# A change to a kernel

A Trainium2 kernel in raw Bass for eight cores. Each change is traced through the code before it is run; then its result is given, and at the end why.

## The inputs

From the reference program:

~~~python
D_MODEL = 1024
BATCH = 8
SEQ = 2048
DEPTH = 2
DEC_BATCH = 128
DEC_SEQ = 4
PAST_LEN = 16384
N_MIXERS = 2
N_RET_LAYERS = (DEPTH + 1) // 2
N_REC_LAYERS = DEPTH // 2
RET_HEADS = 4
RET_DK = D_MODEL // RET_HEADS
RET_DV = 2 * D_MODEL // RET_HEADS
RET_QK = RET_HEADS * RET_DK
RET_VDIM = RET_HEADS * RET_DV
RET_CHUNK = 128
ROPE_BASE = 10000.0
D_RNN = 1280
LRU_BLOCKS = 8
LRU_BS = D_RNN // LRU_BLOCKS
CONV_W = 4
LRU_C = 8.0
D_FF = 2816
ALPHA = (2.0 * DEPTH) ** 0.25
BETA = (8.0 * DEPTH) ** -0.25
LN_EPS = 1e-5
GN_EPS = 1e-6
def setup_inputs(seed: int = 0) -> dict:
    key = jax.random.key(seed)
    ks = jax.random.split(key, 32)
    f32 = jnp.float32
    nrm = lambda k, shape, s: jax.random.normal(k, shape, f32) * s
    u = jax.random.uniform(ks[24], (N_REC_LAYERS, D_RNN), f32, 0.9, 0.999)
    a0 = u ** (1.0 / LRU_C)
    return {
        'x_prompt': nrm(ks[0], (BATCH, SEQ, D_MODEL), 1.0),
        'x_sample': nrm(ks[1], (DEC_BATCH, DEC_SEQ, D_MODEL), 1.0),
        'state_ret': nrm(ks[2], (N_RET_LAYERS, DEC_BATCH, RET_HEADS, RET_DK, RET_DV), 0.5),
        'state_conv': nrm(ks[3], (N_REC_LAYERS, DEC_BATCH, CONV_W - 1, D_RNN), 1.0),
        'state_lru': nrm(ks[4], (N_REC_LAYERS, DEC_BATCH, D_RNN), 0.5),
        'ln_g': 1.0 + nrm(ks[5], (DEPTH, 3, D_MODEL), 0.02),
        'ln_b': nrm(ks[6], (DEPTH, 3, D_MODEL), 0.02),
        'ffn1_w_in': nrm(ks[7], (DEPTH, D_MODEL, 2 * D_FF), D_MODEL ** -0.5),
        'ffn1_w_out': nrm(ks[8], (DEPTH, D_FF, D_MODEL), BETA * D_FF ** -0.5),
        'ffn2_w_in': nrm(ks[9], (DEPTH, D_MODEL, 2 * D_FF), D_MODEL ** -0.5),
        'ffn2_w_out': nrm(ks[10], (DEPTH, D_FF, D_MODEL), BETA * D_FF ** -0.5),
        'ret_w_in': nrm(ks[11], (N_RET_LAYERS, D_MODEL, 2 * RET_QK + 2 * RET_VDIM), D_MODEL ** -0.5),
        'ret_gn_g': 1.0 + nrm(ks[12], (N_RET_LAYERS, RET_VDIM), 0.02),
        'ret_w_out': nrm(ks[13], (N_RET_LAYERS, RET_VDIM, D_MODEL), BETA * RET_VDIM ** -0.5),
        'rec_w_in': nrm(ks[14], (N_REC_LAYERS, D_MODEL, 2 * D_RNN), D_MODEL ** -0.5),
        'rec_conv_w': nrm(ks[15], (N_REC_LAYERS, CONV_W, D_RNN), CONV_W ** -0.5),
        'rec_conv_b': nrm(ks[16], (N_REC_LAYERS, D_RNN), 0.02),
        'rec_w_a': nrm(ks[17], (N_REC_LAYERS, LRU_BLOCKS, LRU_BS, LRU_BS), LRU_BS ** -0.5),
        'rec_b_a': nrm(ks[18], (N_REC_LAYERS, D_RNN), 0.02),
        'rec_w_i': nrm(ks[19], (N_REC_LAYERS, LRU_BLOCKS, LRU_BS, LRU_BS), LRU_BS ** -0.5),
        'rec_b_i': nrm(ks[20], (N_REC_LAYERS, D_RNN), 0.02),
        'rec_lam': jnp.log(a0) - jnp.log1p(-a0),
        'rec_w_out': nrm(ks[21], (N_REC_LAYERS, D_RNN, D_MODEL), BETA * D_RNN ** -0.5),
    }
~~~

## The kernel

This version passes the check below. Parts that the changes do not touch are left out, as marked.

~~~python
import math
from collections import deque
from contextlib import ExitStack
import numpy as np
import concourse.bass as bass
import concourse.mybir as mybir
from concourse.bass_utils import run_bass_kernel_spmd
F32 = mybir.dt.float32
BF16 = mybir.dt.bfloat16
AF = mybir.ActivationFunctionType
ALU = mybir.AluOpType
NCORES = 8
# ... lines 13 to 16 left out
DEC_T = 4
NSAMP = DEC_B // NCORES
NG = 2
PG = SEQ // NG
SG = NSAMP // NG
SCOL = SG * DEC_T
T = PG + SCOL
CN = 512
# ... lines 25 to 28 left out
RC = 10
# ... lines 30 to 46 left out
REG_C = 26880
# ... lines 48 to 52 left out
class Buf:
    __slots__ = ("name", "w", "r", "dsem", "wt", "rt", "we")
    def __init__(self, name):
        self.name = name
        self.w = None
        self.r = {}
        self.dsem = None
        self.wt = 0.0
        self.rt = 0.0
        self.we = None
class FW:
# ... lines 64 to 127 left out
    def dma(self, eng, out, in_, buf, write, is_output=False):
# ... lines 129 to 132 left out
        if buf.dsem is None:
            if buf.name not in self.named:
                self.named[buf.name] = self.new_dsem(buf.name)
            buf.dsem = self.named[buf.name]
        d = buf.dsem
# ... lines 138 to 140 left out
        if write:
            buf.w = tok
            buf.r = {}
        else:
            buf.r["dma" + str(id(d))] = tok
# ... lines 146 to 150 left out
    def replay(self, block):
# ... lines 152 to 159 left out
        @block.sync
        def _(e):
            run("sync", e)
        @block.scalar
        def _(e):
            run("act", e)
        @block.vector
        def _(e):
            run("dve", e)
        @block.gpsimd
        def _(e):
            run("pool", e)
        @block.tensor
# ... lines 173 to 177 left out
        self.on = False
class Pool:
    def __init__(self, name, items):
        self.name = name
        self.free = list(items)
    def put(self, it):
        self.free.append(it)
# ... lines 185 to 188 left out
class Dma:
    __slots__ = ("eng", "out", "in_", "buf", "write", "kb", "is_output")
    def __init__(self, eng, out, in_, buf, write, kb, is_output=False):
        self.eng, self.out, self.in_, self.buf, self.write, self.kb, self.is_output = eng, out, in_, buf, write, kb, is_output
# ... lines 193 to 205 left out
class Sched:
# ... lines 207 to 213 left out
    def spawn(self, gen, prio):
        s = Strand(gen, prio, self.seq)
        self.seq += 1
        self.strands.append(s)
        self.advance(s, None)
# ... lines 219 to 224 left out
    def start(self, r):
# ... lines 226 to 242 left out
        b = r.buf
        return max(t, (max(b.wt, b.rt) if r.write else b.wt) + HOP)
    def emit(self, r, t):
# ... lines 246 to 261 left out
        fw.dma(r.eng, r.out, r.in_, r.buf, r.write, r.is_output)
# ... lines 263 to 266 left out
        if r.write:
            r.buf.wt = done
            r.buf.we = "dma"
            r.buf.rt = 0.0
        else:
            r.buf.rt = max(r.buf.rt, done)
    def run(self):
        while self.strands:
            moved = True
            while moved:
                moved = False
                for s in sorted(self.strands, key=lambda s: (s.prio() if callable(s.prio) else s.prio, s.seq)):
                    r = s.req
                    if isinstance(r, Pool):
# ... lines 281 to 307 left out
            if best is None:
                if self.strands:
                    raise RuntimeError("stuck: " + "; ".join(f"{s.gen.__name__}:{s.req.name if isinstance(s.req, Pool) else s.req}" for s in self.strands))
# ... lines 311 to 314 left out
class Region:
# ... lines 316 to 340 left out
    def buf(self, name, dsem=None):
        b = Buf(name)
        b.r = dict(self.legacy)
        b.rt = self.lt
        b.dsem = dsem
        self.bufs.append(b)
        return b
    def alloc(self, shape_free, dtype):
        esz = 4 if dtype == F32 else 2
        n = int(np.prod(shape_free))
        nb = (n * esz + 31) // 32 * 32
        assert self.off + nb <= self.nbytes, f"region overflow {self.off}+{nb}>{self.nbytes}"
        a = self.ap[:, self.off // 4:(self.off + nb) // 4]
        self.off += nb
        if dtype != F32:
            a = a.bitcast(dtype)
        a = a[:, 0:n]
        if len(shape_free) == 2:
            a = a.rearrange("p (a b) -> p a b", a=shape_free[0])
        elif len(shape_free) == 3:
            a = a.rearrange("p (a b c) -> p a b c", a=shape_free[0], b=shape_free[1])
        return a
# ... lines 363 to 369 left out
CT_LAY, CT_W = _layout([("tri", 512), ("ksc", 16), ("kdec", 16), ("geps", 16), ("triS", 32), ("kscS", 4), ("kdecS", 4),
                        ("gepsS", 4), ("colmask", SG * 32), ("rowmask", SG), ("lneps", 1), ("quarter", 1), ("one", 1),
# ... lines 372 to 375 left out
def build_ctab():
    c = np.zeros((128, CT_W), np.float64)
    def put(name, a, rows=128):
        o, w = CT_LAY[name]
        c[0:rows, o:o + w] = a
# ... lines 381 to 394 left out
    bb, tt = m32 // 4, m32 % 4
    put("triS", ((tt[None, :] >= tt[:, None]) & (bb[None, :] == bb[:, None])).astype(np.float64), rows=32)
    put("kscS", np.stack([np.exp(-LGAM[h] * (tt + 1.0)) / 16.0 for h in range(HEADS)], 1), rows=32)
    put("kdecS", np.stack([np.exp(LGAM[h] * (3.0 - tt)) / 16.0 for h in range(HEADS)], 1), rows=32)
    put("gepsS", np.stack([GN_EPS * np.exp(-2.0 * LGAM[h] * (tt + 1.0)) for h in range(HEADS)], 1), rows=32)
    o, _ = CT_LAY["colmask"]
    for b in range(SG):
        c[:, o + b * 32:o + (b + 1) * 32] = (bb == b).astype(np.float64)[None, :]
    put("rowmask", (bb[:, None] == np.arange(SG)[None, :]).astype(np.float64), rows=32)
# ... lines 404 to 411 left out
def build_rot():
# ... lines 413 to 415 left out
    for g in range(NG):
        pos = np.concatenate([np.arange(g * PG, (g + 1) * PG), np.tile(PAST + np.arange(DEC_T), SG)]).astype(np.float32)
# ... lines 418 to 421 left out
def rec_gate_kcs():
    res = []
    for fo in range(5):
        lo, hi = fo * 128, fo * 128 + 127
# ... lines 426 to 430 left out
GATE_TILES = [(fo, kc) for fo in range(5) for kc in GATE_KCS[fo]]
REC_PAIRS = [(0, 1), (2, 3), (4,), (5, 6), (7, 8), (9,)]
def item_list():
    items = []
    def ffn(nm, l):
        items.extend((f"{nm}in{l}", j, 2048) for j in range(FJ))
        items.extend((f"{nm}out{l}", j, 2048) for j in range(11))
    ffn("f1", 0)
    for h in range(HEADS):
        items.extend(("ret", h * 8 + j, 2048) for j in range(8))
    ffn("f2", 0)
# ... lines 442 to 449 stand in the diff
ITEMS = item_list()
def fm(v, nchunk):
    return np.ascontiguousarray(v.reshape(nchunk, 128).T)
def tiles_of(W, nk, noc):
    t = W.reshape(nk, 128, noc, 128).transpose(2, 0, 1, 3).reshape(noc * nk, 128, 128)
    return t.reshape(-1, 16, 128, 128).transpose(0, 2, 1, 3).reshape(-1, 128, 2048)
def kc_cols(W):
    return W.reshape(KC, 128, W.shape[1]).transpose(1, 0, 2).reshape(128, KC * W.shape[1])
def prep_shared(inp):
    f = lambda a: np.ascontiguousarray(np.asarray(a, dtype=np.float32))
# ... lines 460 to 478 left out
    for nm, base in (("recg", 0), ("recx", D_RNN)):
        out = np.zeros((6, 128, 2048), np.float32)
        for k, pr in enumerate(REC_PAIRS):
            for n, F in enumerate(pr):
                out[k, :, n * 1024:(n + 1) * 1024] = kc_cols(W[:, base + F * 128:base + (F + 1) * 128])
        src[nm] = out
    out = np.zeros((4, 128, 2048), np.float32)
    for a, key in enumerate(("rec_w_a", "rec_w_i")):
        Wb = f(inp[key][0])
        for hf in range(2):
            dense = np.zeros((640, 640), np.float32)
            for nl in range(4):
                dense[nl * 160:(nl + 1) * 160, nl * 160:(nl + 1) * 160] = Wb[hf * 4 + nl]
            for n, (fo, kc) in enumerate(GATE_TILES):
                out[hf * 2 + a, :, n * 128:(n + 1) * 128] = dense[kc * 128:(kc + 1) * 128, fo * 128:(fo + 1) * 128]
    src["recgate"] = out
    src["recout"] = tiles_of(f(inp["rec_w_out"][0]), RC, 8)
    sh["wts"] = np.stack([src[nm][k] for nm, k, _ in ITEMS])
    pt = np.zeros((128, PT_W), np.float32)
    def put(name, a):
        o, w = PT_LAY[name]
        pt[:, o:o + w] = a
# ... lines 501 to 503 left out
    cw = f(inp["rec_conv_w"][0])
    put("conv_w", np.concatenate([fm(cw[j], RC) for j in range(4)], 1))
    put("conv_b", fm(f(inp["rec_conv_b"][0]), RC))
    put("b_a", fm(f(inp["rec_b_a"][0]), RC))
    put("b_i", fm(f(inp["rec_b_i"][0]), RC))
    put("lam", fm(f(inp["rec_lam"][0]), RC))
# ... lines 510 to 513 left out
def prep_core(inp, c):
    f = lambda a: np.asarray(a, dtype=np.float32)
    xp = f(inp["x_prompt"][c])
    xs = f(inp["x_sample"][c * NSAMP:(c + 1) * NSAMP]).reshape(NSAMP * DEC_T, D)
    xall = np.concatenate([xp, xs], axis=0)
    d = {"xT": np.ascontiguousarray(xall.reshape(SEQ + NSAMP * DEC_T, KC, 128).transpose(2, 1, 0))}
    d["sret"] = np.ascontiguousarray(f(inp["state_ret"][0, c * NSAMP:(c + 1) * NSAMP]))
    sc = f(inp["state_conv"][0, c * NSAMP:(c + 1) * NSAMP])
    d["sconvT"] = np.ascontiguousarray(sc.reshape(NG, SG, 3, RC, 128).transpose(0, 4, 3, 1, 2))
    sl = f(inp["state_lru"][0, c * NSAMP:(c + 1) * NSAMP])
    d["slruT"] = np.ascontiguousarray(sl.reshape(NG, SG, RC, 128).transpose(0, 3, 2, 1))
    return d
def build_program():
    nc = bass.Bass("TRN2", target_bir_lowering=False)
    NTOK = SEQ + NSAMP * DEC_T
    def din(name, shape):
        return nc.dram_tensor(name, list(shape), F32, kind="ExternalInput").ap()
    def dout(name, shape):
        return nc.dram_tensor(name, list(shape), F32, kind="ExternalOutput").ap()
    xT_d = din("xT", [128, KC, NTOK])
    sret_d = din("sret", [NSAMP, HEADS, DK, DV])
    sconv_d = din("sconvT", [NG, 128, RC, SG, 3])
    slru_d = din("slruT", [NG, 128, RC, SG])
# ... lines 537 to 543 left out
    convp_d = dout("convT_p", [128, RC, 3])
    convs_d = dout("convT_s", [NG, 128, RC, SG, 3])
    lrup_d = dout("lruT_p", [128, RC])
    lrus_d = dout("lruT_s", [NG, 128, RC, SG])
    st = ExitStack()
    with st:
        fw = FW(nc, st)
        sc = Sched(fw)
        def sb(name, shape, dt):
            return st.enter_context(nc.sbuf_tensor("s_" + name, list(shape), dt))
        xa_t = sb("xa", [128, KC, T], F32)
        xb_t = sb("xb", [128, KC, T], BF16)
        ring_t = [sb(f"wb{i}", [128, 2048], BF16) for i in range(RING)]
        s32_t = sb("s32", [128, HEADS, 2, DV], F32)
        ctab_t = sb("ctab", [128, CT_W], F32)
        ptab_t = sb("ptab", [128, PT_W], F32)
        pder_t = sb("pder", [128, 96 + 40], F32)
        ident_t = sb("ident", [128, 128], BF16)
        ones_t = sb("ones", [128, 128], BF16)
# ... lines 563 to 568 stand in the diff
        zqS_t = sb("zqS", [128, KC, SCOL], BF16)
        lnS_t = sb("lnS", [128, 2, SCOL], F32)
        tS_t = sb("tS", [128, KC, SCOL], F32)
        regA_t = sb("regA", [128, REG_A // 4], F32)
        regB_t = sb("regB", [128, REG_B // 4], F32)
        regC_t = sb("regC", [128, REG_C // 4], F32)
        ps_t = [st.enter_context(nc.psum_tensor(f"ps{i}", [128, 512], F32)) for i in range(8)]
        regs = [Region(regA_t[:], REG_A), Region(regB_t[:], REG_B)]
        regC = Region(regC_t[:], REG_C)
        PS = Pool("ps", [(ps_t[i], Buf(f"ps{i}")) for i in range(8)])
        FP = Pool("fp", [(fp_t[i], Buf(f"fp{i}")) for i in range(NFP)])
        ZQ = Pool("zq", [(zq_t[i], Buf(f"zq{i}")) for i in range(NZQ)])
        SA = Pool("sa", [(sa_t[i], Buf(f"sa{i}")) for i in range(4)])
        xa_b = [[Buf(f"xa{c}_{k}") for k in range(KC)] for c in range(2)] + [Buf("xaS")]
        xb_b = [[Buf(f"xb{c}_{k}") for k in range(KC)] for c in range(2)] + [Buf("xbS")]
        ring_b = [Buf(f"wb{i}") for i in range(RING)]
        s32_b = [[Buf(f"s32_{h}_{f}") for f in range(2)] for h in range(HEADS)]
        ctab_b, ptab_b, pder_b = Buf("ctab"), Buf("ptab"), Buf("pder")
        ident_b, ones_b, onesf_b = Buf("ident"), Buf("ones"), Buf("onesf")
        hc_b = [Buf(f"hc{i}") for i in range(RC)]
        cc_b = [Buf(f"cc{i}") for i in range(RC)]
        zqS_b, lnS_b, tS_b = Buf("zqS"), Buf("lnS"), Buf("tS")
# ... lines 591 to 623 left out
        def act(out, in_, func, reads, writes, bias=None, scale=None):
            def fn(e):
                kw = {}
                if bias is not None:
                    kw["bias"] = bias
                if scale is not None:
                    kw["scale"] = scale
                return e.activation(out=out, in_=in_, func=func, **kw)
            return Op("act", fn, tuple(reads), tuple(writes), 0.2 + width(out) * 0.00085 + (0.1 if scale is not None else 0), TAB.get(func))
        def tt(eng, out, a, b, op, reads, writes):
            n = width(out)
            cost = 0.15 + n * 0.00105 if eng == "dve" else 0.2 + n * 0.0022
            return Op(eng, lambda e: e.tensor_tensor(out=out, in0=a, in1=b, op=op), tuple(reads), tuple(writes), cost)
        def stt(eng, out, a, s, b, op0, op1, reads, writes):
            n = width(out)
            cost = 0.15 + n * 0.00105 if eng == "dve" else 0.2 + n * 0.0022
            return Op(eng, lambda e: e.scalar_tensor_tensor(out=out, in0=a, scalar=s, in1=b, op0=op0, op1=op1),
                      tuple(reads), tuple(writes), cost)
        def ts(eng, out, a, s1, s2, op0, op1, reads, writes):
            n = width(out)
            cost = 0.1 + n * 0.0009 if eng == "dve" else 0.2 + n * 0.0012
            def fn(e):
                if op1 is None:
                    return e.tensor_scalar(out=out, in0=a, scalar1=s1, scalar2=None, op0=op0)
                return e.tensor_scalar(out=out, in0=a, scalar1=s1, scalar2=s2, op0=op0, op1=op1)
            return Op(eng, fn, tuple(reads), tuple(writes), cost)
        def cp(eng, out, a, reads, writes):
            n = width(out)
            cost = 0.1 + n * 0.0009 if eng == "dve" else 0.15 + n * 0.0009
            return Op(eng, lambda e: e.tensor_copy(out=out, in_=a), tuple(reads), tuple(writes), cost)
        def mset(eng, out, val, writes):
            return Op(eng, lambda e: e.memset(out, val), (), tuple(writes), 0.1 + width(out) * 0.0005)
        MUL, ADD, SUB = ALU.mult, ALU.add, ALU.subtract
        def init():
            yield Dma("sync", ptab_t[:], ptab_d[:, :], ptab_b, True, 100)
            yield Dma("sync", ctab_t[:], ctab_d[:, :], ctab_b, True, 500)
            yield mset("dve", ones_t[:], 1.0 / D, (ones_b,))
            yield mset("dve", onesf_t[:], 1.0 / D, (onesf_b,))
            for h in range(HEADS):
                for f in range(2):
                    yield mset("pool", s32_t[:, h, f, :], 0.0, (s32_b[h][f],))
            for i in range(RC):
                yield mset("pool", hc_t[:, i:i + 1], 0.0, (hc_b[i],))
                yield mset("pool", cc_t[:, i, :], 0.0, (cc_b[i],))
            yield ts("dve", pder_t[:, 0:96], ptab_t[:, 0:96], ALPHA, None, MUL, None, (ptab_b,), (pder_b,))
            yield cp("dve", ident_t[:], CT("ident"), (ctab_b,), (ident_b,))
            yield act(PD(96, 106), PT("lam", 0, 10), AF.Exp, (ptab_b,), (pder_b,), scale=-1.0)
            yield act(PD(96, 106), PD(96, 106), AF.Ln, (pder_b, ctab_b), (pder_b,), bias=CT("one"), scale=1.0)
            yield ts("dve", PD(96, 106), PD(96, 106), -0.5 * LRU_C, None, MUL, None, (pder_b,), (pder_b,))
            yield ts("dve", PD(106, 116), PT("b_a", 0, 10), 0.5, None, MUL, None, (ptab_b,), (pder_b,))
            yield ts("dve", PD(116, 126), PT("b_i", 0, 10), 0.5, None, MUL, None, (ptab_b,), (pder_b,))
# ... lines 675 to 708 left out
        def xcols(g, ci):
            return g * PG + ci * CN if ci < 2 else SEQ + g * SCOL
        def loadx(th, g, kc, exb, exa):
# ... lines 712 to 715 left out
            if kc % 2:
                yield cp("pool", xb_t[:, kc, c0:c0 + CN], xs, (xa_b[ci][kc],), (xb_b[ci][kc],))
            else:
                yield act(xb_t[:, kc, c0:c0 + CN], xs, AF.Copy, (xa_b[ci][kc],), (xb_b[ci][kc],))
            exb[kc].on = True
            yield ts("dve", xs, xs, ALPHA, None, MUL, None, (xa_b[ci][kc],), (xa_b[ci][kc],))
            exa[kc].on = True
        def loadxS(g, exb, exa):
            xs = xa_t[:, :, PG:T]
            o = xcols(g, 2)
            yield Dma("sync", xs, xT_d[:, :, o:o + SCOL], xa_b[2], True, 128)
            yield act(xb_t[:, :, PG:T], xs, AF.Copy, (xa_b[2],), (xb_b[2],))
            exb.on = True
            yield ts("dve", xs, xs, ALPHA, None, MUL, None, (xa_b[2],), (xa_b[2],))
            exa.on = True
        def evac(th, oc, it, half, zc, xaev):
# ... lines 732 to 736 left out
            if half:
                yield stt("dve", xs, po[:, :], 0.5, xs, MUL, ADD, (pob, b), (b,))
            else:
                yield tt("dve", xs, po[:, :], xs, ADD, (pob, b), (b,))
            PS.put(it)
            zc[oc] += 1
        def evacS(it, half, zcS, xaev):
# ... lines 744 to 746 left out
            pv = po[:, 0:KC * SCOL].rearrange("p (k n) -> p k n", k=KC)
            if half:
                yield stt("dve", xs, pv, 0.5, xs, MUL, ADD, (pob, xa_b[2]), (xa_b[2],))
            else:
                yield tt("dve", xs, pv, xs, ADD, (pob, xa_b[2]), (xa_b[2],))
            PS.put(it)
            zcS[0] += 1
        def out_pass(th, nk, src, srcS, half, zc, zcS):
            t = 0
            itS = None
            while t < 8 * nk:
                w, wb = yield from getw(th)
                tt_ = 0
                while tt_ < 16 and t < 8 * nk:
# ... lines 761 to 772 left out
                    if th.samp:
# ... lines 774 to 780 left out
                        yield mm(itS[0][:, oc * SCOL:(oc + 1) * SCOL], itS[1], [(wts[i], ss[i][0]) for i in range(m)],
                                 [wb] + [s[1] for s in ss], start=(k == 0), stop=(k + m == nk))
                    if k + m == nk:
                        sc.spawn(evac(th, oc, it, half, zc, th.xa), -1)
# ... lines 785 to 787 left out
            if th.samp:
                sc.spawn(evacS(itS, half, zcS, th.xaS), -1)
        def ln_tail(th, kc, idx, final, g, y, exb, exa):
# ... lines 791 to 794 left out
            if not final:
                yield act(xb_t[:, kc, c0:c0 + CN], z, AF.Identity, (zb, ptab_b), (xb_b[ci][kc],), bias=lb, scale=lg)
                exb[kc].on = True
                def keep():
                    yield ts("dve", z, z, PD(idx * 8 + kc), PD(48 + idx * 8 + kc), MUL, ADD, (zb, pder_b), (zb,))
                    exa[kc].on = True
                sc.spawn(keep(), 3)
                return
            yt, yb = y
            yield act(yt[:, kc, :], yt[:, kc, :], AF.Identity, (yb[kc], ptab_b), (yb[kc],), bias=lb, scale=lg)
            o = xcols(g, ci)
            yield Dma("sync", yT_d[:, kc, o:o + CN], yt[:, kc, :], yb[kc], False, 256, True)
            if g + 1 < NG:
                yield from loadx(th, g + 1, kc, exb, exa)
        def ln(th, idx, final, g, zc, need, exb, exa):
# ... lines 810 to 814 left out
            fb = fp[1]
            zs = [xa_t[:, oc, c0:c0 + CN] for oc in range(KC)]
            zb = xa_b[ci]
            for oc in range(KC):
# ... lines 819 to 823 left out
                if oc == 1:
                    yield tt("pool", S, zs[0], zs[1], ADD, (zb[0], zb[1]), (fb,))
                elif 1 < oc < KC - 1:
                    yield tt("pool", S, S, zs[oc], ADD, (fb, zb[oc]), (fb,))
            p = yield PS
            yield mm(p[0][:, :], p[1], [(onesf_t[:], S), (onesf_t[:], zs[KC - 1])], (onesf_b, fb, zb[KC - 1]))
            yield act(vv, p[0][:, :], AF.Square, (p[1],), (fb,))
            yield tt("dve", vv, q[0][:, :], vv, SUB, (q[1], fb), (fb,))
            PS.put(q)
            yield act(vv, vv, AF.Ln, (fb, ctab_b), (fb,), bias=CT("lneps"), scale=1.0)
            yield act(vv, vv, AF.Exp, (fb,), (fb,), scale=-0.5)
            yield stt("dve", S, p[0][:, :], -1.0, vv, MUL, MUL, (p[1], fb), (fb,))
            PS.put(p)
            y = None
            if final:
                r = regs[ci]
                r.reset()
                y = (r.alloc([KC, CN], F32), [r.buf(f"y{ci}_{k}") for k in range(KC)])
                if th.samp:
                    th.yS = (r.alloc([KC, SCOL], F32), r.buf("yS"))
            left = [KC]
            def apply(kc):
                yield tt("dve", zs[kc], zs[kc], vv, MUL, (zb[kc], fb), (zb[kc],))
                if final:
                    yield tt("dve", y[0][:, kc, :], zs[kc], S, ADD, (zb[kc], fb), (y[1][kc],))
                else:
                    yield tt("dve", zs[kc], zs[kc], S, ADD, (zb[kc], fb), (zb[kc],))
# ... lines 851 to 853 left out
                yield from ln_tail(th, kc, idx, final, g, y, exb, exa)
            for kc in range(KC):
                sc.spawn(apply(kc), -0.9 + 0.05 * kc)
        def lnS(th, idx, final, g, zcS, need, exb, exa):
# ... lines 858 to 861 left out
            p, pb = it
            yield mm(p[:, 0:SCOL], pb, [(onesf_t[:], xa_t[:, kc, PG:T]) for kc in range(KC)], (onesf_b, zb))
            yield act(zqS_t[:], z, AF.Square, (zb,), (zqS_b,))
            yield mm(p[:, SCOL:2 * SCOL], pb, [(ones_t[:], zqS_t[:, kc, :]) for kc in range(KC)], (ones_b, zqS_b))
            r, nm = lnS_t[:, 0, :], lnS_t[:, 1, :]
            yield act(r, p[:, 0:SCOL], AF.Square, (pb,), (lnS_b,))
            yield tt("dve", r, p[:, SCOL:2 * SCOL], r, SUB, (pb, lnS_b), (lnS_b,))
            yield act(r, r, AF.Ln, (lnS_b, ctab_b), (lnS_b,), bias=CT("lneps"), scale=1.0)
            yield act(r, r, AF.Exp, (lnS_b,), (lnS_b,), scale=-0.5)
            yield stt("dve", nm, p[:, 0:SCOL], -1.0, r, MUL, MUL, (pb, lnS_b), (lnS_b,))
            PS.put(it)
            sh = [128, KC, SCOL]
            yield tt("dve", z, z, r.unsqueeze(1).broadcast_to(sh), MUL, (zb, lnS_b), (zb,))
            yield tt("dve", z, z, nm.unsqueeze(1).broadcast_to(sh), ADD, (zb, lnS_b), (zb,))
# ... lines 876 to 931 left out
        def ffn(th, idx, final, g, pre=None):
            ci, c0 = th.ci, th.c0
            yield from wait_x(th)
# ... lines 935 to 990 left out
        def state_loader(g, C):
            for h in range(HEADS):
                for b in range(SG):
                    for fc in range(2):
                        u = yield C["SST"]
                        yield Dma("sync", u[0], sret_d[g * SG + b, h, fc * 128:(fc + 1) * 128, :], u[1], True, 256)
                        C["raw"].append(u)
        def state_caster(C):
            for _ in range(HEADS * SG * 2):
# ... lines 1000 to 1002 left out
                yield act(s[0], u[0], AF.Copy, (u[1],), (s[1],))
                C["units"].append((u, s))
        def rope(g, C, its, n, c0, dst, db, ev, pv=None):
# ... lines 1006 to 1014 left out
            t1, t2, fb = fp[0][:, 0, 0:n], fp[0][:, 1, 0:n], fp[1]
            for half, (ca, cb, op) in enumerate(((cos, sin, SUB), (sin, cos, ADD))):
                yield tt("dve", t1, p1, ca, MUL, (p1b, rb), (fb,))
                yield tt("dve", t2, p2, cb, MUL, (p2b, rb), (fb,))
# ... lines 1019 to 1021 left out
                yield tt("pool", dst[:, half, :], t1, t2, op, (fb,), (db,))
# ... lines 1023 to 1028 left out
        def rstd(gs, gb, lo, n, eps, m):
            mean, var = gs[0:m, lo:lo + n, 6], gs[0:m, lo:lo + n, 7]
            r, nm = gs[0:m, lo:lo + n, 8], gs[0:m, lo:lo + n, 9]
            yield tt("dve", r, var, eps, ADD, (gb, ctab_b), (gb,))
            yield act(r, r, AF.Ln, (gb,), (gb,))
            yield act(r, r, AF.Exp, (gb,), (gb,), scale=-0.5)
            yield stt("dve", nm, mean, -1.0, r, MUL, MUL, (gb,), (gb,))
        def ret_chunk(th, g, h, R, ev, done):
            ci = th.ci
            first = g == 0 and ci == 0
# ... lines 1039 to 1051 left out
            for j in range(4):
# ... lines 1053 to 1056 left out
                yield stt("dve", sT[:, so:so + n], it[0][:, 0:n], CT("ksc", h * 4 + j, h * 4 + j + 1), CT("tri", 0, n), MUL, MUL,
# ... lines 1058 to 1062 left out
            if not first:
                yield act(sbf[:, :, :], s32_t[:, h, :, :], AF.Copy, s32_b[h], (R["sbf"][1],), scale=QC[h])
# ... lines 1065 to 1067 left out
            for i in range(4):
# ... lines 1069 to 1071 left out
                if not first:
# ... lines 1073 to 1076 left out
                if i % 2 == 1:
                    sc.spawn(ret_gn(th, h, R, i - 1), -1.5)
            for f in range(2):
# ... lines 1080 to 1083 left out
                if first:
                    yield cp("dve", s, it[0][:, :], (it[1],), (s32_b[h][f],))
                else:
                    yield stt("dve", s, s, CD[h], it[0][:, :], MUL, ADD, (it[1], s32_b[h][f]), (s32_b[h][f],))
# ... lines 1088 to 1102 left out
            for vc in range(4):
                yield ev["g"][vc]
                q16 = trb[vc // 2][0][:].bitcast(BF16)
                yield stt("dve", sg[:, vc, :], q16[:, (vc % 2) * 512:(vc % 2 + 1) * 512], PT("gn_g", h * 4 + vc), sg[:, vc, :], MUL, MUL,
                          (trb[vc // 2][1], ptab_b, R["sg"][1][vc]), (R["sg"][1][vc],))
# ... lines 1108 to 1110 left out
        def ret_gn(th, h, R, i0):
# ... lines 1112 to 1117 left out
            yield from rstd(gs, gb[i0 // 2], i0, 2, CT("geps", h * 4 + i0, h * 4 + i0 + 2), 128)
# ... lines 1119 to 1124 left out
        def ret_samp(th, g, h, R, C, ev, done):
# ... lines 1126 to 1136 left out
            for f in range(2):
                yield tt("pool", qsm[:, f, :, :], qS[:, f, :].unsqueeze(1).broadcast_to([128, SG, 32]),
                         CT("colmask").rearrange("p (a b) -> p a b", a=SG), MUL, (R["qS"][1], ctab_b), (qsmb,))
            it = yield PS
            yield mm(it[0][0:32, 0:32], it[1], [(kS[:, f, :], qS[:, f, :]) for f in range(2)], (R["kS"][1], R["qS"][1]))
            yield stt("dve", sTS[0:32, :], it[0][0:32, 0:32], CT("kscS", h, h + 1, rows=32), CT("triS", rows=32), MUL, MUL,
# ... lines 1143 to 1148 left out
            for b in range(SG):
                kb = yield C["KDB"]
                yield ts("pool", kb[0][0:32, :], kdS[0:32, :], CT("rowmask", b, b + 1, rows=32), None, MUL, None,
                         (R["kdS"][1], ctab_b), (kb[1],))
                left = [2]
                for f in range(2):
                    yield lambda: len(C["units"]) > 0
                    u, s = C["units"].popleft()
                    yield mm(po[0][0:32, :], po[1], [(qsm[:, f, b, :], s[0])], (qsmb, s[1]), start=False,
                             stop=(b == SG - 1 and f == 1))
                    C["SSB"].put(s)
                    sc.spawn(ret_unit(g, h, b, f, u, kb, left, R, C, n), 2)
            yield Op("dve", lambda e: e.bn_stats(out=gs[0:32, 4, 0:6], in_=po[0][0:32, :]), (po[1],), (gb,), 0.69)
            yield Op("dve", lambda e: e.bn_aggr(out=gs[0:32, 4, 6:8], in_=gs[0:32, 4, 0:6]), (gb,), (gb,), 0.18)
            yield from rstd(gs, gb, 4, 1, CT("gepsS", h, h + 1, rows=32), 32)
# ... lines 1164 to 1170 left out
            for vc in range(4):
                yield stt("dve", sgS[:, vc, :], p16[:, vc * 32:(vc + 1) * 32], PT("gn_g", h * 4 + vc), sgS[:, vc, :], MUL, MUL,
                          (it[1], ptab_b, R["sgS"][1]), (R["sgS"][1],))
            PS.put(it)
            yield lambda: n[0] == 2 * SG
            done.on = True
        def ret_unit(g, h, b, f, u, kb, left, R, C, n):
# ... lines 1178 to 1182 left out
            yield stt("dve", u[0], u[0], CDS[h], it[0][:, :], MUL, ADD, (it[1], u[1]), (u[1],))
            PS.put(it)
            n[0] += 1
            yield Dma("sync", rets_d[g * SG + b, h, f * 128:(f + 1) * 128, :], u[0], u[1], False, 256, True)
            C["SST"].put(u)
        def retention(th, idx, g):
            ci, c0 = th.ci, th.c0
            yield from wait_x(th)
# ... lines 1191 to 1194 left out
            def new(nm, shape, dt=BF16, nb=None):
                R[nm] = (r.alloc(shape, dt), r.buf(f"{nm}{ci}") if nb is None else [r.buf(f"{nm}{ci}_{i}") for i in range(nb)])
# ... lines 1197 to 1205 left out
            if th.samp:
                new("qS", [2, SCOL])
                new("kS", [2, SCOL])
                new("kdS", [256])
                new("vS", [DV])
                new("sgS", [4, SCOL])
# ... lines 1212 to 1217 left out
            for h in range(HEADS):
# ... lines 1219 to 1223 left out
                for a in ("q", "k"):
                    w, wb = yield from getw(th)
# ... lines 1226 to 1231 left out
                    sc.spawn(rope(g, C, its, CN, c0, R[a + "T"][0], R[a + "T"][1], ev[a]), -1)
                    if th.samp:
# ... lines 1234 to 1237 left out
                        sc.spawn(rope(g, C, (it,), SCOL, PG, R[a + "S"][0], R[a + "S"][1], ev[a + "S"],
                                      (it[0][:, 0:32], it[0][:, 32:64])), -1)
                    th.pos += 1
                sc.spawn(ret_chunk(th, g, h, R, ev, done), -2)
                if th.samp:
                    sc.spawn(ret_samp(th, g, h, R, C, ev, doneS), 2.5)
                w0, wb0 = yield from getw(th)
# ... lines 1245 to 1250 left out
                for c in range(4):
                    it = yield PS
                    yield mm(it[0][:, :], it[1], [(xs[kc][:, c * 128:(c + 1) * 128], wv[kc]) for kc in range(KC)], [wb0, wb1] + xb_b[ci])
                    sc.spawn(evac_copy(it, R["v"][0][:, c, :], it[0][:, :], R["v"][1][c], AF.Copy, ev["v"][c]), -1)
                if th.samp:
                    it = yield PS
                    yield mm(it[0][0:32, :], it[1], [(xS[kc], wv[kc]) for kc in range(KC)], [wb0, wb1, xb_b[2]])
                    sc.spawn(evac_copy(it, R["vS"][0][0:32, :], it[0][0:32, :], R["vS"][1], AF.Copy, ev["vS"]), -1)
                th.pos += 2
                itS = None
                for vc in range(4):
                    if vc % 2 == 0:
                        w, wb = yield from getw(th)
# ... lines 1264 to 1267 left out
                    sc.spawn(evac_copy(it, R["sg"][0][:, vc, :], it[0][:, :], R["sg"][1][vc], AF.Silu, ev["g"][vc]), -1)
                    if th.samp:
# ... lines 1270 to 1273 left out
                        if vc == 3:
                            sc.spawn(evac_copy(itS, R["sgS"][0], itS[0][:, 0:128].rearrange("p (a b) -> p a b", a=4), R["sgS"][1],
# ... lines 1276 to 1285 left out
                yield from out_pass(th, 4, lambda k: (R["sg"][0][:, k, :], R["sg"][1][k], on),
                                    (lambda k: (R["sgS"][0][:, k, :], R["sgS"][1], on)) if th.samp else None, False, zc, zcS)
            after()
        conv_seq = [0] * RC
        lru_seq = [0] * RC
        def rec_begin(g):
            regC.reset()
            C = {"a": []}
            for ci in range(2):
                n = CN + (SCOL if ci else 0)
                C["a"].append((regC.alloc([5, n], F32), [regC.buf(f"ra{ci}_{i}") for i in range(5)]))
            C["cvs"] = (regC.alloc([RC, SG * 3], F32), regC.buf("cvs"))
# ... lines 1298 to 1305 stand in the diff
                yield Dma("sync", C["lrs"][0], slru_d[g], C["lrs"][1], True, 40)
                yield cp("pool", C["xps"][0].rearrange("p r (b t) -> p r b t", b=SG)[:, :, :, 0:3],
                         C["cvs"][0].rearrange("p r (b t) -> p r b t", b=SG), (C["cvs"][1],), C["xps"][1])
                C["pre"].on = True
            sc.spawn(go(), 2)
        def rec_conv(th, g, F, it, itS, so, xc, xcb, ev, lastS):
            ci = th.ci
            first = g == 0 and ci == 0
            p, pb = it
            x, xbuf = xc
            cw = [PT("conv_w", j * 10 + F) for j in range(4)]
            C = shared["rec"]
            yield act(x[:, 0:CN], p[:, :], AF.Identity, (pb, ptab_b), (xbuf,), bias=PT("conv_b", F), scale=cw[3])
            for s in (1, 2, 3):
# ... lines 1320 to 1327 stand in the diff
            if th.samp:
                yield C["pre"]
                xp = C["xps"][0][:, F, :].rearrange("p (b t) -> p b t", b=SG)
                xpb = C["xps"][1][F]
                yield act(xp[:, :, 3:7], itS[0][:, so:so + SCOL].rearrange("p (b t) -> p b t", b=SG), AF.Copy, (itS[1],), (xpb,))
                if lastS:
                    PS.put(itS)
# ... lines 1335 to 1341 stand in the diff
            n = CN + (SCOL if th.samp else 0)
            fp = yield FP
            ti, fb = fp[0][:, 0, 0:n], fp[1]
            yield act(a[:, 0:CN], ir[0][:, :], AF.Tanh, (ir[1], pder_b), (ab,), bias=PD(106 + F), scale=0.5)
            PS.put(ir)
            yield act(ti[:, 0:CN], ii[0][:, :], AF.Tanh, (ii[1], pder_b), (fb,), bias=PD(116 + F), scale=0.5)
            PS.put(ii)
            if th.samp:
                yield act(a[:, CN:n], iS[0][:, 0:SCOL], AF.Tanh, (iS[1], pder_b), (ab,), bias=PD(106 + F), scale=0.5)
                yield act(ti[:, CN:n], iS[0][:, SCOL:2 * SCOL], AF.Tanh, (iS[1], pder_b), (fb,), bias=PD(116 + F), scale=0.5)
                PS.put(iS)
            yield stt("dve", xc[0], ti, 1.0, xc[0], ADD, MUL, (fb, xc[1]), (xc[1],))
            FP.put(fp)
            yield act(a, a, AF.Exp, (ab, pder_b), (ab,), bias=PD(96 + F), scale=PD(96 + F))
            ev.on = True
        def rec_scan(th, g, F, a, ab, xc, gh, ghb, evg, evf):
            ci = th.ci
            n = CN + (SCOL if th.samp else 0)
            C = shared["rec"]
            u, ub = xc
            fp = yield FP
            sq, hs, fb = fp[0][:, 0, 0:n], fp[0][:, 1, 0:n], fp[1]
            yield tt("pool", sq, a, a, MUL, (ab,), (fb,))
            yield act(sq, sq, AF.Sqrt, (fb, ctab_b), (fb,), bias=CT("quarter"), scale=-0.25)
            yield tt("dve", u, u, sq, MUL, (ub, fb), (ub,))
            if th.samp:
# ... lines 1368 to 1377 stand in the diff
            yield cp("act", hc_t[:, F:F + 1], hs[:, CN - 1:CN], (fb,), (hc_b[F],)) if False else \
                cp("pool", hc_t[:, F:F + 1], hs[:, CN - 1:CN], (fb,), (hc_b[F],))
            lru_seq[F] = g * 2 + ci + 1
            if th.samp:
# ... lines 1382 to 1388 stand in the diff
            ci, c0 = th.ci, th.c0
            yield from wait_x(th)
            C = shared["rec"]
            r = regs[ci]
            r.reset()
            n = CN + (SCOL if th.samp else 0)
            gh = r.alloc([RC, n], BF16)
            ghb = [r.buf(f"gh{ci}_{F}") for F in range(RC)]
            xct = r.alloc([5, n], F32)
            xcbt = r.alloc([5, n], BF16)
            xcs = [(xct[:, i, :], r.buf(f"xc{ci}_{i}")) for i in range(5)]
            xcbs = [(xcbt[:, i, :], r.buf(f"xcb{ci}_{i}")) for i in range(5)]
            at, abs_ = C["a"][ci]
            evg = [Ev() for _ in range(RC)]
            evf = [Ev() for _ in range(RC)]
            xs = [xb_t[:, kc, c0:c0 + CN] for kc in range(KC)]
            xS = [xb_t[:, kc, PG:T] for kc in range(KC)]
            for hf in range(2):
                evc = [Ev() for _ in range(5)]
                evr = [Ev() for _ in range(5)]
# ... lines 1409 to 1416 stand in the diff
                            it = yield PS
                            w3 = w[:, m * 1024:(m + 1) * 1024].rearrange("p (k c) -> p k c", k=KC)
                            yield mm(it[0][:, :], it[1], [(w3[:, kc, :], xs[kc]) for kc in range(KC)], [wb] + xb_b[ci])
                            lastS = m == len(REC_PAIRS[k]) - 1
                            if th.samp:
                                if itS is None:
                                    itS = yield PS
                                yield mm(itS[0][:, m * 32:m * 32 + 32], itS[1], [(w3[:, kc, :], xS[kc]) for kc in range(KC)],
                                         [wb, xb_b[2]])
                            fl = F - hf * 5
                            if kind == "x":
                                sc.spawn(rec_conv(th, g, F, it, itS, m * 32, xcs[fl], xcbs[fl], evc[fl], lastS), -1)
# ... lines 1429 to 1434 stand in the diff
                    yield lambda: ths[0].pos > i1
                yield lambda: loaded[i1]
                wi, wib = ring_t[i1 % RING], ring_b[i1 % RING]
                t = 0
                for fo in range(5):
                    kcs = GATE_KCS[fo]
                    for kc in kcs:
                        yield evc[kc]
                    ir = yield PS
                    ii = yield PS
                    iS = (yield PS) if th.samp else None
                    F = hf * 5 + fo
                    rd = [xcbs[kc][1] for kc in kcs]
                    for a, (it, w, wb) in enumerate(((ir, wa, wab), (ii, wi, wib))):
                        wt = [w[:, (t + i) * 128:(t + i + 1) * 128] for i in range(len(kcs))]
                        yield mm(it[0][:, :], it[1], [(wt[i], xcbs[kc][0][:, 0:CN]) for i, kc in enumerate(kcs)], [wb] + rd)
                        if th.samp:
                            yield mm(iS[0][:, a * 32:a * 32 + 32], iS[1], [(wt[i], xcbs[kc][0][:, CN:n]) for i, kc in enumerate(kcs)],
                                     [wb] + rd)
                    t += len(kcs)
                    sc.spawn(rec_gate(th, F, fo, ir, ii, iS, at[:, fo, :], abs_[fo], xcs[fo], evr[fo]), -1)
                th.pos += 2
                def scans(hf=hf, evr=evr):
                    for fo in range(5):
# ... lines 1459 to 1466 stand in the diff
            after()
            if th.samp:
                def fin():
                    yield cp("pool", C["cvs"][0].rearrange("p r (b t) -> p r b t", b=SG),
                             C["xps"][0].rearrange("p r (b t) -> p r b t", b=SG)[:, :, :, 4:7], C["xps"][1], (C["cvs"][1],))
                    yield Dma("sync", convs_d[g].rearrange("p r b t -> p r (b t)"), C["cvs"][0], C["cvs"][1], False, 120, True)
                    yield Dma("sync", lrus_d[g], C["lro"][0], C["lro"][1], False, 40, True)
                sc.spawn(fin(), 3)
                if g == NG - 1:
                    def fin2():
                        yield Dma("sync", convp_d[:, :, :], cc_t[:], CCALL, False, 15, True)
                        yield Dma("sync", lrup_d[:, :], hc_t[:], HCALL, False, 5, True)
                    for b, al in ((cc_b, CCALL), (hc_b, HCALL)):
# ... lines 1480 to 1482 left out
                    sc.spawn(fin2(), 3)
        CCALL, HCALL = Buf("ccall"), Buf("hcall")
        def rec_gelu(th, F, it, itS, so, gh, ghb, ev, lastS):
            yield act(gh[:, F, 0:CN], it[0][:, :], AF.Gelu_apprx_tanh, (it[1],), (ghb,))
            PS.put(it)
            if th.samp:
                yield act(gh[:, F, CN:CN + SCOL], itS[0][:, so:so + SCOL], AF.Gelu_apprx_tanh, (itS[1],), (ghb,))
# ... lines 1490 to 1492 left out
        def thread(th):
            for g in range(NG):
                lead = th.ci == 0
                yield from ffn(th, 0, False, g, (lambda: ret_begin(g)) if lead else None)
                yield from retention(th, 1, g)
                yield from ffn(th, 2, False, g)
                yield from ffn(th, 3, False, g, (lambda: rec_begin(g)) if lead else None)
                yield from rglru(th, 4, g)
                yield from ffn(th, 5, True, g)
        sc.spawn(init(), -5)
        for kc in range(KC):
            sc.spawn(loadx(ths[0], 0, kc, ths[0].xb, ths[0].xa), -4)
        for kc in range(KC):
            sc.spawn(loadx(ths[1], 0, kc, ths[1].xb, ths[1].xa), -3)
        def startS():
            yield from loadxS(0, XS0[0], XS0[1])
        XS0 = (ths[1].xbS, ths[1].xaS)
        sc.spawn(startS(), -3)
        sc.spawn(loader(), 0)
        sc.spawn(thread(ths[0]), ths[0].prio)
        sc.spawn(thread(ths[1]), ths[1].prio)
        sc.run()
        fw.finish()
        with nc.Block() as block:
            fw.replay(block)
# ... lines 1518 to 1550 left out
~~~

## The check

Each version is built for the chip and then run in the instruction-level simulator with its race detector on. The run must end, and the outputs must be finite and agree with the reference within bounds. A version can fail by a data race, a semaphore race, a deadlock, NaN or inf, wrong values, a read of memory that it has not written, or a refusal by the build. The simulator fills memory that was never written with NaN and refuses most reads of bytes that still belong to an earlier tile. The race detector takes semaphore waits and drains, with what follows from them, as order. Queue order serves between TensorE's matmuls and transposes, except in the row-tile case below; on another engine it does not order a compute instruction's write after an earlier compute instruction's read, whatever the distance. It also counts as data races, when nothing orders them, two engines on one PSUM bank and 32-partition quadrant, reads included; two matmuls from different row tiles of one tiling mode into one bank and quadrant; and two Pool instructions in which different Q7 cores both read or both write the same 16 partitions, the cores being counted from each operand's start partition. A wait on an engine's compute instruction covers its earlier compute instructions. Most reads of SBUF or PSUM bytes last written under another tensor's name are refused, padding included.

## Change 1, to the kernel above

~~~diff
--- before.py
+++ after.py
@@ -442,8 +442,10 @@
     ffn("f1", 1)
     for hf in range(2):
         items.extend(("recx", k, 1024 * len(REC_PAIRS[k])) for k in range(hf * 3, hf * 3 + 3))
-        items.extend(("recg", k, 1024 * len(REC_PAIRS[k])) for k in range(hf * 3, hf * 3 + 3))
+        first, last = (range(3), range(0)) if hf == 0 else (range(3, 4), range(4, 6))
+        items.extend(("recg", k, 1024 * len(REC_PAIRS[k])) for k in first)
         items.extend(("recgate", hf * 2 + k, 128 * len(GATE_TILES)) for k in range(2))
+        items.extend(("recg", k, 1024 * len(REC_PAIRS[k])) for k in last)
     items.extend(("recout", k, 2048) for k in range(5))
     ffn("f2", 1)
     return items
@@ -563,6 +565,9 @@
         onesf_t = sb("onesf", [128, 128], F32)
         hc_t = sb("hc", [128, RC], F32)
         cc_t = sb("cc", [128, RC, 3], F32)
+        bnd_t = sb("bnd", [128, RC, 3], F32)
+        bn2_t = sb("bn2", [128, RC, 3], F32)
+        bnd_b = [Buf(f"bnd{i}") for i in range(RC)]
         fp_t = [sb(f"fp{i}", [128, 2, CN + SCOL], F32) for i in range(NFP)]
         zq_t = [sb(f"zq{i}", [128, CN], BF16) for i in range(NZQ)]
         sa_t = [sb(f"sa{i}", [128, CN], BF16) for i in range(4)]
@@ -1298,8 +1303,9 @@
             C["xps"] = (regC.alloc([RC, SG * 7], F32), [regC.buf(f"xps{i}") for i in range(RC)])
             C["lrs"] = (regC.alloc([RC, SG], F32), regC.buf("lrs"))
             C["lro"] = (regC.alloc([RC, SG], F32), regC.buf("lro"))
-            C["t8"] = (regC.alloc([SG], F32), regC.buf("t8"))
+            C["t8"] = (regC.alloc([RC, SG], F32), [regC.buf(f"t8_{i}") for i in range(RC)])
             C["pre"] = Ev()
+            C["XT"] = Pool("xt", [(regC.alloc([SCOL], F32), regC.buf(f"xt{i}")) for i in range(3)])
             shared["rec"] = C
             def go():
                 yield Dma("sync", C["cvs"][0], sconv_d[g].rearrange("p r b t -> p r (b t)"), C["cvs"][1], True, 120)
@@ -1320,8 +1326,14 @@
                 yield stt("dve", x[:, s:CN], p[:, 0:CN - s], cw[3 - s], x[:, s:CN], MUL, ADD, (pb, ptab_b, xbuf), (xbuf,))
             yield lambda: conv_seq[F] == g * 2 + ci
             if not first:
-                for s in (1, 2, 3):
-                    yield stt("dve", x[:, 0:s], cc_t[:, F, 3 - s:3], cw[3 - s], x[:, 0:s], MUL, ADD, (cc_b[F], ptab_b, xbuf), (xbuf,))
+                bt, bb = bnd_t[:, F, :], bnd_b[F]
+                yield ts("pool", bt[:, 0:3], cc_t[:, F, 0:3], cw[0], None, MUL, None, (cc_b[F], ptab_b), (bb,))
+                b2 = bn2_t[:, F, :]
+                yield ts("pool", b2[:, 0:2], cc_t[:, F, 1:3], cw[1], None, MUL, None, (cc_b[F], ptab_b), (bb,))
+                yield ts("pool", b2[:, 2:3], cc_t[:, F, 2:3], cw[2], None, MUL, None, (cc_b[F], ptab_b), (bb,))
+                yield tt("pool", bt[:, 0:2], bt[:, 0:2], b2[:, 0:2], ADD, (bb,), (bb,))
+                yield tt("pool", bt[:, 0:1], bt[:, 0:1], b2[:, 2:3], ADD, (bb,), (bb,))
+                yield tt("dve", x[:, 0:3], x[:, 0:3], bt, ADD, (bb, xbuf), (xbuf,))
             yield cp("dve", cc_t[:, F, :], p[:, CN - 3:CN], (pb,), (cc_b[F],))
             PS.put(it)
             conv_seq[F] = g * 2 + ci + 1
@@ -1335,7 +1347,11 @@
                 xv = x[:, CN:CN + SCOL].rearrange("p (b t) -> p b t", b=SG)
                 yield act(xv, xp[:, :, 3:7], AF.Identity, (xpb, ptab_b), (xbuf,), bias=PT("conv_b", F), scale=cw[3])
                 for j in (2, 1, 0):
-                    yield stt("dve", xv, xp[:, :, j:j + 4], cw[j], xv, MUL, ADD, (xpb, ptab_b, xbuf), (xbuf,))
+                    xt = yield C["XT"]
+                    tv = xt[0].rearrange("p (b t) -> p b t", b=SG)
+                    yield ts("pool", tv, xp[:, :, j:j + 4], cw[j], None, MUL, None, (xpb, ptab_b), (xt[1],))
+                    yield tt("pool", xv, xv, tv, ADD, (xt[1], xbuf), (xbuf,))
+                    C["XT"].put(xt)
             yield cp("pool", xcb[0], x, (xbuf,), (xcb[1],))
             ev.on = True
         def rec_gate(th, F, fo, ir, ii, iS, a, ab, xc, ev):
@@ -1368,10 +1384,10 @@
                 yield C["pre"]
                 a0 = a[:, CN:n].rearrange("p (b t) -> p b t", b=SG)[:, :, 0]
                 u0 = u[:, CN:n].rearrange("p (b t) -> p b t", b=SG)[:, :, 0]
-                t8, t8b = C["t8"]
-                yield tt("dve", t8, a0, C["lrs"][0][:, F, :], MUL, (ab, C["lrs"][1]), (t8b,))
-                yield tt("dve", u0, u0, t8, ADD, (ub, t8b), (ub,))
-                yield mset("dve", a0, 0.0, (ab,))
+                t8, t8b = C["t8"][0][:, F, :], C["t8"][1][F]
+                yield tt("pool", t8, a0, C["lrs"][0][:, F, :], MUL, (ab, C["lrs"][1]), (t8b,))
+                yield tt("pool", u0, u0, t8, ADD, (ub, t8b), (ub,))
+                yield mset("pool", a0, 0.0, (ab,))
             yield lambda: lru_seq[F] == g * 2 + ci
             yield Op("dve", lambda e: e.tensor_tensor_scan(out=hs, data0=a, data1=u, initial=hc_t[:, F:F + 1], op0=MUL, op1=ADD),
                      (ab, ub, hc_b[F]), (fb,), 0.1 + n * 0.0022)
@@ -1382,7 +1398,7 @@
                 yield cp("pool", C["lro"][0][:, F, :], hs[:, CN:n].rearrange("p (b t) -> p b t", b=SG)[:, :, DEC_T - 1], (fb,),
                          (C["lro"][1],))
             yield evg
-            yield tt("dve", gh, gh, hs, MUL, (fb, ghb), (ghb,))
+            yield tt("pool", gh, gh, hs, MUL, (fb, ghb), (ghb,))
             FP.put(fp)
             evf.on = True
         def rglru(th, idx, g):
@@ -1409,8 +1425,8 @@
                 if hf == 1:
                     for fo in range(5):
                         yield evf[fo]
-                for kind in ("x", "g"):
-                    for k in range(hf * 3, hf * 3 + 3):
+                def block(kind, ks):
+                    for k in ks:
                         w, wb = yield from getw(th)
                         itS = None
                         for m, F in enumerate(REC_PAIRS[k]):
@@ -1429,6 +1445,8 @@
                             else:
                                 sc.spawn(rec_gelu(th, F, it, itS, m * 32, gh, ghb[F], evg[F], lastS), -1)
                         th.pos += 1
+                yield from block("x", range(hf * 3, hf * 3 + 3))
+                yield from block("g", range(3) if hf == 0 else range(3, 4))
                 wa, wab = yield from getw(th)
                 i1 = th.pos + 1
                 if ci == 1:
@@ -1459,8 +1477,10 @@
                         yield evr[fo]
                     for fo in range(5):
                         F = hf * 5 + fo
-                        sc.spawn(rec_scan(th, g, F, at[:, fo, :], abs_[fo], xcs[fo], gh[:, F, :], ghb[F], evg[F], evf[F]), -0.5 + 0.01 * fo)
+                        sc.spawn(rec_scan(th, g, F, at[:, fo, :], abs_[fo], xcs[fo], gh[:, F, :], ghb[F], evg[F], evf[F]), -0.5 - (0.6 if ci == 0 else 0) + 0.01 * fo)
                 sc.spawn(scans(), -0.5)
+                if hf == 1:
+                    yield from block("g", range(4, 6))
             zc, zcS, after = begin_ln(th, idx, False, g, 1)
             yield from out_pass(th, RC, lambda k: (gh[:, k, 0:CN], ghb[k], evf[k]),
                                 (lambda k: (gh[:, k, CN:n], ghb[k], evf[k])) if th.samp else None, False, zc, zcS)
~~~

### Trace

**Step 1. The hunks, in order.**
- `item_list`: for hf 0 the order is recx 0-2, recg 0-2, two recgate. For hf 1 it becomes recx 3-5, recg 3, recgate 2-3, recg 4-5.
- SBUF: `bnd_t` and `bn2_t` are added, each [128, 10, 3] F32, with `bnd_b[F]` covering both.
- `rec_begin`: `t8` grows to [10, 8] with ten Bufs. A pool `XT` of three [32] F32 slots is added in regC.
- `rec_conv` boundary: three DVE `stt` become five Pool ops and one DVE add.
- `rec_conv` samples: each DVE `stt` becomes a Pool `ts` and a Pool `tt` through an `XT` slot.
- `rec_scan`: `t8`, `u0` and the `a0` memset move to Pool, and so does the `gh` product.
- `rglru`: the loop becomes the generator `block(kind, ks)`. Recg 4-5 is consumed after the gates and after `scans` is spawned. The scan priority of ci 0 falls by 0.6.

**Step 2. Does consumption match the item order?** hf 0: `block("x", range(0, 3))`, `block("g", range(3))`, then gates with `th.pos += 2`. That is positions 0-2, 3-5, 6-7. hf 1: x 3-5 at 8-10, g 3 at 11, gates at 12-13, g 4-5 at 14-15. The list gives the same sixteen, with `k` indexing the six rows of `src["recg"]`. Pairs (5,6), then (7,8) and (9,) cover F 5 to 9 once each. `i1 = th.pos + 1` names the second gate item, 13 on the second trip. `block` reads `hf`, `evc` and `itS` either as its own locals or as the current loop's values, because it is drained by `yield from` in the same iteration. The order agrees.

**Step 3. Does regC still hold it?** With SG = 8 and SCOL = 32: `a` takes 5·512·4 = 10240 and 5·544·4 = 10880; `cvs` 960; `xps` 2240; `lrs` 320; `lro` 320; `t8` 320; `XT` 3·128 = 384. The sum is 25664, against `REG_C = 26880`, and every piece is a multiple of 32. It fits. Outside the regions the growth is 240 bytes per partition; the total cannot be formed because RING, NFP and the region sizes are left out.

**Step 4. Is the boundary sum the same?** Old: x[0] gets cc[2]·cw2 + cc[1]·cw1 + cc[0]·cw0, x[1] gets cc[2]·cw1 + cc[1]·cw0, x[2] gets cc[2]·cw0. New: `bt[0:3]` = cc[0:3]·cw0; `b2[0:2]` = cc[1:3]·cw1; `b2[2:3]` = cc[2]·cw2. Then bt[0:2] gains b2[0:2] and bt[0] gains b2[2]. So bt[0] = cc0·cw0 + cc1·cw1 + cc2·cw2, bt[1] = cc1·cw0 + cc2·cw1, bt[2] = cc2·cw0. All equal. Every element of `bt` and `b2` is written before it is read, so no unwritten bytes are met. The `first` case skips the whole branch, as before.

**Step 5. Are the boundary accesses ordered?** The page on the GPSIMD engine in the Trainium skill warns that consecutive Pool instructions are no barrier between cores. Here every operand starts at partition 0 and spans 128, so each core meets only its own partitions. Each op names `bb` in reads and writes, so the adds carry a dependence on the last Pool write of `bb`, and a wait on that covers the earlier ones. The DVE add reads `bb`, and the copy `cp("dve", cc_t[:, F, :] ...)` writes `cc_b[F]`, which the Pool ops listed as read. The next thread enters only after `conv_seq[F]` has moved. How FW turns this into waits is left out.

**Step 6. Does FW order a write after a read on one engine?** `XT` may hand the same slot back on each trip j = 2, 1, 0: `ts` then writes `tv` after the earlier `tt` read it, both on Pool. The printed code holds a test: the old boundary ended with a DVE `stt` reading `cc_t[:, F, 0:3]`, followed by the DVE `cp` writing `cc_t`, with no dependence on that `stt` other than the `cc_b[F]` read entry. That version passes a detector which does not accept queue order for this case, so read entries on the same engine are honoured on DVE. Nothing printed singles out Pool, though lines 64 to 127 are not shown. The slot's Buf is in both lists. A residual doubt stays there.

**Step 7. Sample taps and legality.** `xv` is `x[:, CN:544]`, first written by ACT with tap 3, then raised by cw[2], cw[1] and cw[0] times `xp[:, :, j:j+4]`; the sum is unchanged. `xp` columns 0-2 come from `go`, after `yield C["pre"]`, and 3-6 from ACT. All Pool operands added are SBUF: `xp`, `xv`, `tv`, `cc_t`, `ptab`, `bt`, `b2`, `a`, `u`, `t8`, `lrs`, `gh`, `hs`. `p` and `itS`, which are PSUM, are still read only by ACT and DVE. A [P, 1] scalar on a Pool `ts` already appears with `rowmask`. A slot is held only across two ops, so `XT` cannot starve.

**Step 8. The scan on Pool.** `sq` reads `a`; `t8` reads `a0`; `u0` adds `t8`; the memset then clears `a0`. The `u0` add waits for `t8`, an earlier Pool instruction, which covers the reads of `a` ahead of it, so the memset follows them. The DVE scan lists `ab` and `ub` and so follows both Pool writes. `gh` on Pool reads `fb` and `ghb`; `evf` is set after the op is emitted, and `out_pass` lists `ghb[k]`. `FP.put` leaves `fb` carrying the Pool read for the next holder.

**Step 9. Can the late gelu block deadlock?** `rec_scan` takes an FP slot and then does `yield evg`. For F = 7, 8, 9 that event now comes from `block("g", range(4, 6))`, which needs weights and PS. `rec_gate` holds `ir`, `ii` and `iS` while it waits for FP. The suspected cycle: ci 0 scans hold every FP slot, ci 1 gates hold eight banks (3 + 3 + 2), and the ci 0 gelu matmuls want a bank. The new priority, -1.1 against -1 for gates, favours scans for FP.

Testing it: ci 1 may start its gates only when `ths[0].pos > i1`, which becomes true at ci 0's `th.pos += 2`, and ci 0 then runs straight into its request for F = 7. The ci 0 scans are spawned only once all five `evr` are on, after fifteen ACT passes (two Tanh and one Exp per gate). The three gelu matmuls fit in that time if weights are loaded. `rec_gelu` takes no FP. For the cycle all three of F 7-9 would have to lag.

NFP, RING and `prio` are left out, so it is unlikely rather than closed. For ci 1's late block, ci 0 is by then likely in `out_pass`, whose `evac` takes no FP, so banks should return. In hf 0 all five gelus precede the gates, and the hf 1 entry wait on `evf[0..4]` is met.

**Step 10. Weighing.** No certain fault was found: sums, order, space and operands agree. Possible ones are a stuck schedule from step 9, found at build, and behind it a Pool write-after-read in FW. The riskiest new access is the `XT` slot rewrite, closed by `(xt[1], xbuf)` being listed as read by the `tt`. The forecast is a pass.

Verdict before the run: it passes the check (chance of passing: 79 in 100).

### Result

The version passed the check. It also gave the right result on a Trainium2 chip.

## Why change 1 passed

A near version was refused by the build:

~~~text
ValueError: I-11754: Engine Pool is invalid for TensorScalarPtr instruction. Must be DVE. A scalar_tensor_tensor runs only on the Vector engine (DVE), and the compiler refuses the program. Use nc.vector.scalar_tensor_tensor
  line 169, in replay: @block.gpsimd
  line 171, in _: run("pool", e)
  line 158, in run: ins = ent[1](e)
  line 644, in <lambda>: return Op(eng, lambda e: e.scalar_tensor_tensor(out=out, in0=a, scalar=s, in1=b, op0=op0, op1=op1),
~~~

From that version to this one (the hunks that bear on the fault; one other is left out):

~~~diff
--- before.py
+++ after.py
@@ -567,4 +567,5 @@
         cc_t = sb("cc", [128, RC, 3], F32)
         bnd_t = sb("bnd", [128, RC, 3], F32)
+        bn2_t = sb("bn2", [128, RC, 3], F32)
         bnd_b = [Buf(f"bnd{i}") for i in range(RC)]
         fp_t = [sb(f"fp{i}", [128, 2, CN + SCOL], F32) for i in range(NFP)]
@@ -1303,6 +1304,7 @@
             C["lrs"] = (regC.alloc([RC, SG], F32), regC.buf("lrs"))
             C["lro"] = (regC.alloc([RC, SG], F32), regC.buf("lro"))
-            C["t8"] = (regC.alloc([SG], F32), regC.buf("t8"))
+            C["t8"] = (regC.alloc([RC, SG], F32), [regC.buf(f"t8_{i}") for i in range(RC)])
             C["pre"] = Ev()
+            C["XT"] = Pool("xt", [(regC.alloc([SCOL], F32), regC.buf(f"xt{i}")) for i in range(3)])
             shared["rec"] = C
             def go():
@@ -1327,8 +1329,11 @@
                 bt, bb = bnd_t[:, F, :], bnd_b[F]
                 yield ts("pool", bt[:, 0:3], cc_t[:, F, 0:3], cw[0], None, MUL, None, (cc_b[F], ptab_b), (bb,))
-                yield stt("pool", bt[:, 0:2], cc_t[:, F, 1:3], cw[1], bt[:, 0:2], MUL, ADD, (cc_b[F], ptab_b, bb), (bb,))
-                yield stt("pool", bt[:, 0:1], cc_t[:, F, 2:3], cw[2], bt[:, 0:1], MUL, ADD, (cc_b[F], ptab_b, bb), (bb,))
+                b2 = bn2_t[:, F, :]
+                yield ts("pool", b2[:, 0:2], cc_t[:, F, 1:3], cw[1], None, MUL, None, (cc_b[F], ptab_b), (bb,))
+                yield ts("pool", b2[:, 2:3], cc_t[:, F, 2:3], cw[2], None, MUL, None, (cc_b[F], ptab_b), (bb,))
+                yield tt("pool", bt[:, 0:2], bt[:, 0:2], b2[:, 0:2], ADD, (bb,), (bb,))
+                yield tt("pool", bt[:, 0:1], bt[:, 0:1], b2[:, 2:3], ADD, (bb,), (bb,))
                 yield tt("dve", x[:, 0:3], x[:, 0:3], bt, ADD, (bb, xbuf), (xbuf,))
-            yield act(cc_t[:, F, :], p[:, CN - 3:CN], AF.Copy, (pb,), (cc_b[F],))
+            yield cp("dve", cc_t[:, F, :], p[:, CN - 3:CN], (pb,), (cc_b[F],))
             PS.put(it)
             conv_seq[F] = g * 2 + ci + 1
@@ -1343,5 +1348,9 @@
                 yield act(xv, xp[:, :, 3:7], AF.Identity, (xpb, ptab_b), (xbuf,), bias=PT("conv_b", F), scale=cw[3])
                 for j in (2, 1, 0):
-                    yield stt("pool", xv, xp[:, :, j:j + 4], cw[j], xv, MUL, ADD, (xpb, ptab_b, xbuf), (xbuf,))
+                    xt = yield C["XT"]
+                    tv = xt[0].rearrange("p (b t) -> p b t", b=SG)
+                    yield ts("pool", tv, xp[:, :, j:j + 4], cw[j], None, MUL, None, (xpb, ptab_b), (xt[1],))
+                    yield tt("pool", xv, xv, tv, ADD, (xt[1], xbuf), (xbuf,))
+                    C["XT"].put(xt)
             yield cp("pool", xcb[0], x, (xbuf,), (xcb[1],))
             ev.on = True
~~~

The change could most easily have broken in moving multiply-adds from DVE to Pool. The helper `stt` takes any `eng` and even prices the non-DVE case, so nothing in it stops `"pool"`. The near version used it that way: `yield stt("pool", bt[:, 0:2], ...)` and `yield stt("pool", bt[:, 0:1], ...)` at the chunk boundary, and `yield stt("pool", xv, xp[:, :, j:j + 4], ...)` for the sample taps. Its build stopped in the lambda of `e.scalar_tensor_tensor` under `run("pool", e)`: such an instruction "runs only on the Vector engine (DVE)". The message does not say which of the three calls came first. The deciding rule comes from the message.

Here each call is split into a Pool `ts` (multiply by a per-partition scalar) and a Pool `tt` (add). Products go to `b2`, in `bn2_t`, or to an `XT` slot. The boundary sums stay equal: `bt[:, 0:1]` collects three taps, `bt[:, 1:2]` two and `bt[:, 2:3]` one, and one DVE add puts them into `x[:, 0:3]`. The remaining `stt` calls printed all name `"dve"`, which also protected the earlier kernel.

The trace in hindsight. The forecast was right. Steps 4 and 7 carried it: equal sums, and SBUF operands for Pool. Step 7 looked for a precedent on Pool only for `ts`, in the `rowmask` call; it did not ask of the other opcodes whether they may run on Pool, the point on which the near version failed.

Step 5 is false at "Each op names `bb` in reads and writes": the three `ts` name `bb` only as a write, the two Pool `tt` name it as both, and the DVE add only reads it.

The sum 25664, the item positions and the 240 bytes recount correctly. Steps 5 and 6 rest on left-out FW lines. Step 9 rests on unseen NFP, RING and `prio`, and on a guess about relative progress. The pass settles that this schedule does not get stuck and that the checker found no race in the slot rewrite.

To carry over. When fused DVE operations are moved to Pool, check that Pool accepts the instruction itself as well as that its operands avoid PSUM. A multiply-add `scalar_tensor_tensor` whose output is also its addend can become, on Pool, a `tensor_scalar` and a `tensor_tensor` with a scratch buffer.
